# A change to a kernel

A Trainium2 kernel in raw Bass. Each change is traced through the code before it is run; then its result is given, and at the end why.

## The inputs

From the reference program:

~~~python
D_MODEL = 1024
BATCH = 1
SEQ = 256
DEPTH = 2
POOL_WINDOWS = (2, 4, 8, 16)
N_POOL_GROUPS = len(POOL_WINDOWS)
POOL_WIDTH = D_MODEL // 2
POOL_GROUP = POOL_WIDTH // N_POOL_GROUPS
POOL_OUT_GROUP = D_MODEL // N_POOL_GROUPS
ATTN_HEADS = 8
HEAD_DIM = 64
ATTN_WIDTH = ATTN_HEADS * HEAD_DIM
MOBA_BLOCK = 256
MOBA_TOPK = 3
Q_CHUNK = 16
N_BRANCHES = 2
IN_WIDTH = POOL_WIDTH + 3 * ATTN_WIDTH + N_BRANCHES * D_MODEL
PEER_HEADS = 8
PEER_NKEYS = 128
PEER_EXPERTS = PEER_NKEYS * PEER_NKEYS
PEER_QDIM = 256
PEER_HALF = PEER_QDIM // 2
PEER_TOPK = 16
TOKEN_CHUNK = 128
EPS = 1e-6
kernel_name = "hybrid_pool_moba_peer_trunk"
_drawn_inputs = setup_inputs
def setup_inputs(seed: int = 0) -> dict:
    key = jax.random.key(seed)
    ks = jax.random.split(key, 14)
    f = jnp.float32
    nrm = lambda k_, shape, s: jax.random.normal(k_, shape, f) * s
    return {
        "x": nrm(ks[0], (BATCH, SEQ, D_MODEL), 1.0),
        "mix_norm": 1.0 + nrm(ks[1], (DEPTH, D_MODEL), 0.02),
        "w_in": nrm(ks[2], (DEPTH, D_MODEL, IN_WIDTH), D_MODEL ** -0.5),
        "w_pool": nrm(ks[3], (DEPTH, N_POOL_GROUPS, POOL_GROUP, POOL_OUT_GROUP), POOL_GROUP ** -0.5),
        "pool_scale": 1.0 + nrm(ks[4], (DEPTH, D_MODEL), 0.02),
        "w_attn_up": nrm(ks[5], (DEPTH, ATTN_WIDTH, D_MODEL), ATTN_WIDTH ** -0.5),
        "w_out": nrm(ks[6], (DEPTH, D_MODEL, D_MODEL), D_MODEL ** -0.5),
        "ffn_norm": 1.0 + nrm(ks[7], (DEPTH, D_MODEL), 0.02),
        "peer_wq": nrm(ks[8], (DEPTH, D_MODEL, PEER_HEADS * PEER_QDIM), D_MODEL ** -0.5),
        "peer_keys": nrm(ks[9], (DEPTH, 2, PEER_NKEYS, PEER_HALF), PEER_HALF ** -0.5),
        "peer_u": nrm(ks[10], (DEPTH, PEER_EXPERTS, D_MODEL), D_MODEL ** -0.5),
        "peer_v": nrm(ks[11], (DEPTH, PEER_EXPERTS, D_MODEL), PEER_HEADS ** -0.5),
        "final_norm": 1.0 + nrm(ks[12], (D_MODEL,), 0.02),
    }
def setup_inputs(seed=0):
    import zlib
    import numpy as np
    out = dict(_drawn_inputs(seed))
    spreads = {}
    factors = {}
    for name, (base, spread) in spreads.items():
        noise = np.random.default_rng([zlib.crc32(name.encode()), seed]).standard_normal(out[name].shape)
        drawn = base * np.exp(spread * noise) if base else spread * noise
        out[name] = __import__('jax').numpy.asarray(drawn.astype(out[name].dtype))
    for name, factor in factors.items():
        out[name] = (out[name] * factor).astype(out[name].dtype)
    return out
~~~

## The kernel

This version passes the check below. Parts that the changes do not touch are left out, as marked.

~~~python
from contextlib import ExitStack
from math import ceil
import numpy as np
import concourse.bass as bass
from concourse import mybir
F32 = mybir.dt.float32
U32 = mybir.dt.uint32
ALU = mybir.AluOpType
ACT = mybir.ActivationFunctionType
AX = mybir.AxisListType
P = 128
S = 256
NT = S // P
D = 1024
KC = D // P
HEADS, DH = 8, 64
WINDOWS = (2, 4, 8, 16)
NG = len(WINDOWS)
GOUT = D // NG
AW = HEADS * DH
NA = AW // P
PH, NK, TOPK = 8, 128, 16
NHP = 2 * PH
HK = PH * TOPK
EXPERTS = NK * NK
EPS = 1e-6
LOWEST = -3.0e38
MASKED = -1.0e30
BANK = 512
GELU_C = (2.0 / np.pi) ** 0.5
MIX_START = 3
CHUNK_TICKS = (5, 6, 7, 8, 9, 10, 12, 13, 14, 15, 17, 18, 20, 21, 23, 24, 25, 26, 31, 32.5, 34, 35.5,
               42, 45, 48, 51, 54, 57, 60, 63)
EASY = range(29, 46)
CW = 256
CHUNK = KC * CW
UPW = 512
C_Q, C_K, C_V, C_P, C_GATE = 0, 2, 4, 6, 8
C_UP = C_GATE + 8
C_OUT = C_UP + 2
C_PQ = C_OUT + 4
CHUNKS = C_PQ + 8
W_SLOTS = 2
HELD = 12
HELD_CHUNKS = range(C_UP, C_UP + HELD)
SLOT_CHUNKS = [c for c in range(CHUNKS) if c not in HELD_CHUNKS]
EARLY = C_UP
NEXT_CHUNKS = (C_K, C_K + 1, C_V, C_V + 1)
HEAD_PAIRS = [(hd, hd + 2) for hd in range(HEADS) if hd % 4 < 2]
HEAD_ORDER = [hd for heads in HEAD_PAIRS for hd in heads]
RING = 7
TICKS = HK // 2
DIAGS = 3
COLS = 16
NEVER = 1 << 30
DMA_SCRATCH = 2048
OUTS = 4
HALVED = 4
REACH = max(WINDOWS)
C_ID = 0
C_IOTA = C_ID + P
C_GAIN = C_IOTA + TOPK
C_DIST = C_GAIN + 2 * KC
C_SHORT = C_DIST + S
C_END = C_SHORT + NG * REACH
G_FFN, G_POOL, G_FINAL = 0, KC, 2 * KC
G_ROWS = 3 * KC
KEYS = 2 * NK
SIDE = KEYS + 2 * KC
def constants(gains):
    c = np.zeros((P, C_END), np.float32)
    c[:, C_GAIN:C_DIST] = gains
    c[:, C_ID:C_ID + P] = np.eye(P, dtype=np.float32)
    c[:, C_IOTA:C_GAIN] = np.arange(TOPK)
    q, k = np.arange(P)[:, None] + (NT - 1) * P, np.arange(S)[None, :]
    c[:, C_DIST:C_SHORT] = np.where(k <= q, k - q, MASKED)
    for g, w in enumerate(WINDOWS):
        c[:, C_SHORT + g * REACH:C_SHORT + (g + 1) * REACH] = w / np.minimum(np.arange(REACH) + 1, w)
    return c
def weight_chunks(w_in, w_attn_up, w_out, peer_wq):
    depth = w_in.shape[0]
    def cut(w, width):
        k = w.shape[1] // P
        return w.reshape(depth, k, P, -1, width).transpose(0, 3, 2, 1, 4).reshape(depth, -1, P, k * width)
    w_in = np.concatenate([w_in[:, :, AW:4 * AW], w_in[:, :, :AW], w_in[:, :, 4 * AW:]], axis=2)
    return np.concatenate([cut(w_in, CW), cut(w_attn_up, UPW), cut(w_out, CW), cut(peer_wq, CW)], axis=1)
def sides(mix_norm, ffn_norm, peer_keys):
    depth = mix_norm.shape[0]
    gains = np.stack([mix_norm, ffn_norm], axis=1).reshape(depth, 2 * KC, P).transpose(0, 2, 1)
    return np.concatenate([peer_keys.transpose(0, 3, 1, 2).reshape(depth, P, KEYS), gains], axis=2)
def gain_rows(ffn_norm, pool_scale, final_norm):
    depth = ffn_norm.shape[0]
    rows = np.stack([ffn_norm, pool_scale, np.broadcast_to(final_norm, ffn_norm.shape)], axis=1)
    return rows.reshape(depth, G_ROWS, P)
def build(nc, consts, chunks, uv, x, side, rows, w_pool, pool_scale, out):
    depth = side.shape[0]
    windows = depth * NT
    with ExitStack() as ctx:
        def sb(name, shape, dt=F32):
            return ctx.enter_context(nc.sbuf_tensor(name, shape, dt))
        def sem(name):
            return ctx.enter_context(nc.semaphore(name))
        cst = sb("cst", [P, C_END])
        ident = cst[:, C_ID:C_ID + P]
        iota16 = cst[:, C_IOTA:C_IOTA + TOPK]
        xs = sb("xs", [P, NT * D])
        tok = sb("tok", [P, D])
        hT = sb("hT", [P, KC, P])
        gains = sb("gains", [G_ROWS, P])
        beside = sb("beside", [P, SIDE])
        keysT = beside[:, 0:KEYS].rearrange("p (a n) -> p a n", a=2)
        first_gainT = cst[:, C_GAIN:C_DIST].rearrange("p (n k) -> p n k", n=2)
        later_gainT = beside[:, KEYS:].rearrange("p (n k) -> p n k", n=2)
        wpool = sb("wpool", [P, NG, GOUT])
        held = sb("held", [P, HELD, CHUNK])
        wring = sb("wring", [P, W_SLOTS, CHUNK])
        carry = sb("carry", [P, NG * REACH])
        carried = carry[:, :].rearrange("p (g n) -> p g n", n=REACH)
        v_sb = sb("v_sb", [P, NT * AW])
        kT = sb("kT", [P, NA, P])
        mix = sb("mix", [P, NG * (REACH + P)])
        qT = oT = mix[:, 0:NA * P].rearrange("p (a n) -> p a n", n=P)
        reached = mix[:, :].rearrange("p (g n) -> p g n", n=REACH + P)
        mT = reached[:, :, 0:P]
        stat = sb("stat", [P, 2, 3])
        warm = sb("warm", [P, 3])
        smax = sb("smax", [P, HEADS])
        ssum = sb("ssum", [P, HEADS])
        srec = sb("srec", [P, HEADS])
        sv = sb("sv", [P, 2, TOPK])
        si = sb("si", [P, 2, TOPK], U32)
        sif = sb("sif", [P, 2, TOPK])
        cv = sb("cv", [P, TOPK])
        ci = sb("ci", [P, TOPK], U32)
        cab = sb("cab", [P, 2, TOPK], U32)
        best = sb("best", [P, 2])
        cabf = sb("cabf", [P, 2, TOPK])
        picked = sb("picked", [P, 2, TOPK])
        cmax = sb("cmax", [P, 1])
        gsum = sb("gsum", [P, 1])
        prob = sb("prob", [P, HK])
        expert = sb("expert", [P, HK], U32)
        last_halves = sb("last_halves", [P, 2, HALVED], U32)
        half_ssq = sb("half_ssq", [P, 1])
        buf1 = sb("buf1", [P, 2 * D])
        gates = buf1[:, :]
        pqT = score = buf1[:, :].rearrange("p (a n) -> p a n", a=NHP)
        buf2 = sb("buf2", [P, HEADS * S])
        soft = softT = buf2[:, :].rearrange("p (h n) -> p h n", h=HEADS)
        later_kT = soft[:, HEAD_PAIRS[-1][0]:HEAD_PAIRS[-1][1] + 1:2, :]
        tmp = junk = buf2[:, 0:D]
        rinv_all = buf2[:, 0:P]
        merged = buf2[:, D:2 * D]
        mergedT = merged.rearrange("p (k n) -> p k n", n=P)
        ring = sb("ring", [P, RING, 2 * D])
        next_hT_made = ring[:, 0, D:2 * D].rearrange("p (k n) -> p k n", n=P)
        next_hT = buf1[:, D:2 * D].rearrange("p (k n) -> p k n", n=P)
        dots = sb("dots", [P, COLS])
        half_p = sb("half_p", [P, COLS])
        sq = sb("sq", [P, 2])
        arg = sb("arg", [P, 2])
        th = sb("th", [P, 2])
        wgt = sb("wgt", [P, COLS])
        diag = sb("diag", [P, DIAGS, P])
        gelu_bias = sb("gelu_bias", [P, 1])
        banks = [ctx.enter_context(nc.psum_tensor(f"bank{i}", [P, BANK], F32)) for i in range(6)]
        ybank = [ctx.enter_context(nc.psum_tensor(f"ybank{i}", [P, BANK], F32)) for i in range(2)]
        row_landed = [sem(f"row_landed{i}") for i in range(RING)]
        last_v_landed = [sem(f"last_v_landed{i}") for i in range(HALVED)]
        held_landed = [sem(f"held_landed{i}") for i in range(HELD)]
        w_landed = [sem(f"w_landed{i}") for i in range(W_SLOTS)]
        early_landed = [sem(f"early_landed{i}") for i in range(1, RING)]
        gain_spread = sem("gain_spread")
        next_moved = sem("next_moved")
        x_in = [sem(f"x_in{t}") for t in range(NT)]
        ident_in = sem("ident_in")
        tables_in = sem("tables_in")
        side_in = sem("side_in")
        gains_in = sem("gains_in")
        scale_in = sem("scale_in")
        wpool_in = sem("wpool_in")
        out_in = sem("out_in")
        w_used = sem("w_used")
        bank_full = sem("bank_full")
        a_done, v_done = sem("a_done"), sem("v_done")
        ssq_done = sem("ssq_done")
        rinv_done = sem("rinv_done")
        root_done = sem("root_done")
        rinv_copied = sem("rinv_copied")
        wpool_scaled = sem("wpool_scaled")
        smax_done = sem("smax_done")
        exp_done = sem("exp_done")
        srec_done = sem("srec_done")
        soft_done = sem("soft_done")
        merged_done = sem("merged_done")
        x_mixed = sem("x_mixed")
        p_copied = sem("p_copied")
        carry_made = sem("carry_made")
        cmax_done = sem("cmax_done")
        top_exp = sem("top_exp")
        prob_ready = sem("prob_ready")
        expert_ready = sem("expert_ready")
        dve_step = sem("dve_step")
        dot_done = sem("dot_done")
        act_step = sem("act_step")
        wgt_done = sem("wgt_done")
        diag_done = sem("diag_done")
        dve_summed = sem("dve_summed")
        pe_summed = sem("pe_summed")
        x_final = sem("x_final")
        gained = sem("gained")
        normed_a, normed_v = sem("normed_a"), sem("normed_v")
        bias_set = sem("bias_set")
        def gain_of(layer):
            return later_gainT if layer else first_gainT
        def x_of(tile):
            return xs[:, tile * D:(tile + 1) * D]
        def normed(t):
            return buf2[:, t * D:(t + 1) * D]
        def blocks(b):
            return b[:, :].rearrange("p (k n) -> p k n", n=P)
        def when(w, tick):
            return TICKS * (w - 1) + MIX_START + tick
        first_heads = [(-10, -8, -0.5), (1, 2, 3), (6, 7, 8), (9, 10, 11), (12, 13, 15), (17, 18, 20), (21, 23, 24),
                       (26, 27, 29)]
        later_heads = (46.5, 52, 57, 63, 68.5, 74, 79, 84)
        last_heads = (46.5, 52, 63, 70, 77, 84, 91, 98)
        first_queries = (-19, -17, 2, 3.5, 5, 6.5, 8, 9.5)
        second_queries = (9, 10)
        def chunk_tick(w, c):
            if w == 1 and c < C_K:
                return when(w, second_queries[c])
            return when(w, CHUNK_TICKS[c])
        def after_queries(w, tick):
            return when(w, tick + 4 if w == 1 else tick)
        def query_tick(w, h):
            return when(w, CHUNK_TICKS[C_PQ + h]) if w else first_queries[h]
        def score_tick(w, h):
            return query_tick(w, h) + (2 if w else 1.5)
        def head_tick(w, h, step):
            if w == 0:
                return first_heads[h][step]
            return when(w, (last_heads if w == windows - 1 else later_heads)[h] + 2 * step)
        shared = {ceil(chunk_tick(w, c)) for w in range(1, windows) for c in range(CHUNKS)
                  if w > 1 or c not in NEXT_CHUNKS}
        shared |= {when(w, n) for w in range(1, windows) for n in EASY} | {ceil(n) for n in first_queries}
        shared |= {TICKS * w for w in range(1, windows)}
        def rows_on_tensor(t):
            return (1,) if t in shared else (0, 1)
        def rows_on_vector(t):
            return tuple(r for r in range(2) if r not in rows_on_tensor(t))
        def experts_of(w, h):
            return PH * w + h + 3
        halved_from = windows * HK - HALVED
        def tensor_rows(t):
            return sum(len(rows_on_tensor(i)) for i in range(t))
        def vector_rows(t):
            return 2 * t - tensor_rows(t)
        def advance(running, tick):
            for mix in running:
                while mix[1] <= tick:
                    mix[1] = next(mix[0], NEVER)
        def streamed(mixes, stream_row):
            running = [[mix, -NEVER] for mix in mixes]
            advance(running, -1)
            for t in range(windows * TICKS):
                for r in range(2):
                    stream_row(t, r)
                    advance(running, t - (1 - r) / 2)
        job, reads, freed = {}, [], {}
        def early(w, c):
            return w == 0 and c < EARLY or w == 1 and c in NEXT_CHUNKS
        slot_order = [(w, c) for w in range(windows) for c in SLOT_CHUNKS if not early(w, c)]
        slot_turns = {use: n for n, use in enumerate(slot_order)}
        def early_place(w, c):
            if w == 0:
                return c % (RING - 1), c // (RING - 1)
            i = RING - 1 - len(NEXT_CHUNKS) + NEXT_CHUNKS.index(c)
            return i, len(range(i, EARLY, RING - 1))
        def norm_turn(m):
            return {1: 2, 2: 1}.get(m, m)
        def filled_bank(engine, w, name):
            engine.wait_ge(bank_full, job[w, name] + 1)
            return banks[job[w, name] % len(banks)]
        def read(w, name):
            done = reads[job[w, name]]
            return done, sum(d is done for d in reads[:job[w, name] + 1])
        def claimed(pe, w, name, reader):
            n = len(reads)
            job[w, name] = n
            reads.append(reader)
            if n >= len(banks):
                done = reads[n - len(banks)]
                pe.wait_ge(done, sum(d is done for d in reads[:n - len(banks) + 1]))
            return banks[n % len(banks)]
        def everywhere(pe, w, row, name):
            for n in range(2):
                b = claimed(pe, w, f"{name}{n}", v_done)
                for j in range(4):
                    r = row + 4 * n + j
                    ins = pe.matmul(b[:, j * P:(j + 1) * P], ident[0:G_ROWS, r:r + 1].to_broadcast([G_ROWS, P]),
                                    gains[:, :], start=True, stop=True)
                ins.then_inc(bank_full, 1)
        def tensor_mix(pe, w):
            tile, layer = w % NT, w // NT
            sources = tile + 1
            def claim(name, reader):
                return claimed(pe, w, name, reader)
            def filled(name, ins):
                ins.then_inc(bank_full, 1)
                return bank_full, job[w, name] + 1
            def turn(name, reader, lo, n, of=tile):
                b = claim(name, reader)
                for j in range(n):
                    ins = pe.transpose(b[:, j * P:(j + 1) * P], x_of(of)[:, (lo + j) * P:(lo + j + 1) * P], ident)
                filled(name, ins)
            def turn_mixed(n):
                lo, blocks_ = ((0, 4), (4, 2), (6, 2))[n]
                pe.wait_ge(x_mixed, OUTS * w + (lo + blocks_) // 2)
                turn(f"g{n}", a_done, lo, blocks_)
            def weights(c, width=CW, w=w):
                def split(rows):
                    return [rows[:, lo:lo + width] for lo in range(0, rows.shape[1], width)]
                if c in HELD_CHUNKS:
                    pe.wait_ge(held_landed[c - C_UP], 16 * (layer + 1))
                    return split(held[:, c - C_UP, :])
                if early(w, c):
                    i, before = early_place(w, c)
                    pe.wait_ge(early_landed[i], 16 * (before + 1))
                    return split(ring[:, i + 1, :])
                n = slot_turns[w, c]
                pe.wait_ge(w_landed[n % W_SLOTS], 16 * (n // W_SLOTS + 1))
                return split(wring[:, n % W_SLOTS, :])
            def through(c, ins, w=w):
                ins.then_inc(w_used, 1)
                freed[w, c] = (w_used, sum(s is w_used for s, _ in freed.values()) + 1)
            def due(c):
                return query_tick(w, c - C_PQ) if c >= C_PQ else chunk_tick(w, c)
            def rows_by(c, name, reader):
                yield due(c)
                b = claim(name, reader)
                for m in range(2):
                    if m:
                        yield due(c + 1)
                    wt = weights(c + m)
                    for k in range(KC):
                        ins = pe.matmul(b[:, m * CW:(m + 1) * CW], hT[:, k, :], wt[k][:, :],
                                        start=(k == 0), stop=(k == KC - 1))
                    if m == 0:
                        through(c, ins)
                freed[w, c + 1] = filled(name, ins)
            def cols_by(c, name, n, reader=a_done):
                yield due(c)
                b = claim(name, reader)
                for m in range(n):
                    if m:
                        through(c + m - 1, ins)
                        yield due(c + m)
                    wt = weights(c + m)
                    for half in range(2):
                        lo = half * P
                        for k in range(KC):
                            if c == C_Q and m == half == 0 and k % 4 == 0:
                                pe.wait_ge(*read(w, f"h{k // 4}"))
                            ins = pe.matmul(b[:, m * CW + lo:m * CW + lo + P], wt[k][:, lo:lo + P], hT[:, k, :],
                                            start=(k == 0), stop=(k == KC - 1))
                freed[w, c + n - 1] = filled(name, ins)
            def next_keys_values():
                pe.wait_ge(next_moved, 1)
                b = claimed(pe, 1, "k", a_done)
                for m in range(2):
                    wt = weights(C_K + m, w=1)
                    for lo in range(0, CW, P):
                        for k in range(KC):
                            ins = pe.matmul(b[:, m * CW + lo:m * CW + lo + P], wt[k][:, lo:lo + P], next_hT[:, k, :],
                                            start=(k == 0), stop=(k == KC - 1))
                    if m == 0:
                        through(C_K, ins, w=1)
                ins.then_inc(bank_full, 1)
                freed[1, C_K + 1] = bank_full, job[1, "k"] + 1
                b = claimed(pe, 1, "v", a_done)
                for m in range(2):
                    wt = weights(C_V + m, w=1)
                    for k in range(KC):
                        ins = pe.matmul(b[:, m * CW:(m + 1) * CW], next_hT[:, k, :], wt[k][:, :],
                                        start=(k == 0), stop=(k == KC - 1))
                    if m == 0:
                        through(C_V, ins, w=1)
                ins.then_inc(bank_full, 1)
                freed[1, C_V + 1] = bank_full, job[1, "v"] + 1
            def first_query():
                wt = weights(C_PQ)
                sides = [claim(f"pq0{'ab'[r]}", a_done) for r in range(2)]
                for n, ks in enumerate((range(4), range(4, 6), range(6, KC))):
                    if n:
                        pe.wait_ge(*read(w, f"g{n}"))
                    for r in range(2):
                        for k in ks:
                            ins = pe.matmul(sides[r][:, 0:P], wt[k][:, r * P:(r + 1) * P], hT[:, k, :],
                                            start=(k == 0), stop=(k == KC - 1))
                        if n == 2:
                            freed[w, C_PQ] = filled(f"pq0{'ab'[r]}", ins)
                for r in range(2):
                    pe.wait_ge(*read(w, f"pq0{'ab'[r]}"))
                    filled(f"score0{'ab'[r]}", pe.matmul(claim(f"score0{'ab'[r]}", a_done)[:, 0:NK], pqT[:, r, :],
                                                         keysT[:, r, :], start=True, stop=True))
            yield after_queries(w, 3)
            if w == 0:
                pe.wait_ge(ident_in, 16)
            if w < NT:
                pe.wait_ge(x_in[w], 16)
            else:
                pe.wait_ge(x_final, 2 * (w - NT + 1))
            turn("h0", v_done, 0, 4)
            turn("h1", v_done, 4, 4)
            def spread_rinv(name, m):
                pe.wait_ge(root_done, norm_turn(m) + 1)
                b = claim(name, rinv_copied)
                filled(name, pe.matmul(b[:, 0:P], stat[:, 0, 2:3].to_broadcast([P, P]), ident, start=True, stop=True))
            spread_rinv("rinv", 2 * w)
            if w == 0:
                pe.wait_ge(x_in[1], 16)
                turn("next0", v_done, 0, 4, of=1)
                turn("next1", v_done, 4, 4, of=1)
            yield from cols_by(C_Q, "q", 2)
            if w == 0:
                spread_rinv("next_rinv", 2)
            if w != 1:
                yield from cols_by(C_K, "k", 2)
                yield from rows_by(C_V, "v", a_done)
            yield when(w, 11.5 if w == 1 else 11)
            pe.wait_ge(*read(w, "q" if w == 1 else "k"))
            for n, heads in enumerate(HEAD_PAIRS):
                b = claim(f"qk{n}", v_done)
                for m, hd in enumerate(heads):
                    o, c = (hd % 2) * DH, hd // 2
                    for s in range(sources):
                        its = later_kT[o:o + DH, c // 2, (c % 2) * P:(c % 2 + 1) * P] if s else kT[o:o + DH, c, :]
                        ins = pe.matmul(b[:, m * S + s * P:m * S + (s + 1) * P], qT[o:o + DH, c, :], its,
                                        start=True, stop=True)
                filled(f"qk{n}", ins)
            yield from cols_by(C_P, "p", 2, v_done)
            yield from cols_by(C_GATE, "gate0", 2)
            yield when(w, 16)
            if tile == 0 and layer:
                pe.wait_ge(gains_in, 16 * (layer + 1))
                everywhere(pe, w, G_POOL, "scale")
            yield from cols_by(C_GATE + 2, "gate1", 2)
            yield when(w, 19)
            pe.wait_ge(soft_done, HEADS * (w + 1))
            for hd in range(0, HEADS, 2):
                b = claim(f"soft{hd // 2}", a_done)
                for m in range(2):
                    for s in range(sources):
                        ins = pe.transpose(b[:, m * S + s * P:m * S + (s + 1) * P],
                                           soft[:, hd + m, s * P:(s + 1) * P], ident)
                filled(f"soft{hd // 2}", ins)
            yield when(w, 20)
            pe.wait_ge(*read(w, "p"))
            pe.wait_ge(wpool_scaled, layer + 1)
            for n in range(2):
                b = claim(f"pool{n}", v_done)
                for j in range(4):
                    g, lo = 2 * n + j // 2, (j % 2) * P
                    ins = pe.matmul(b[:, j * P:(j + 1) * P], wpool[:, g, lo:lo + P], mT[:, g, :],
                                    start=True, stop=True)
                filled(f"pool{n}", ins)
            yield from cols_by(C_GATE + 4, "gate2", 2)
            yield when(w, 23)
            pe.wait_ge(*read(w, "soft3"))
            b = claim("o", a_done)
            for hd in range(HEADS):
                o, c = (hd % 2) * DH, hd // 2
                for s in range(sources):
                    ins = pe.matmul(b[o:o + DH, c * P:(c + 1) * P],
                                    v_sb[:, s * AW + hd * DH:s * AW + (hd + 1) * DH],
                                    softT[:, hd, s * P:(s + 1) * P], start=(s == 0), stop=(s == sources - 1))
            filled("o", ins)
            yield from cols_by(C_GATE + 6, "gate3", 2)
            for n in range(2):
                yield due(C_UP + n)
                if n == 0:
                    pe.wait_ge(*read(w, "o"))
                wt, b = weights(C_UP + n, UPW), claim(f"up{n}", v_done)
                for j in range(4):
                    for c in range(NA):
                        ins = pe.matmul(b[:, j * P:(j + 1) * P], wt[c][:, j * P:(j + 1) * P], oT[:, c, :],
                                        start=(c == 0), stop=(c == NA - 1))
                freed[w, C_UP + n] = filled(f"up{n}", ins)
            for n in range(OUTS):
                if w == 0 and n == OUTS - 1:
                    turn_mixed(0)
                yield due(C_OUT + n)
                wt, b = weights(C_OUT + n), claim(f"out{n}", x_mixed)
                for k in range(KC):
                    if n == 0 and k % 4 == 0:
                        pe.wait_ge(merged_done, 2 * w + k // 4 + 1)
                    ins = pe.matmul(b[:, 0:CW], mergedT[:, k, :], wt[k][:, :], start=(k == 0), stop=(k == KC - 1))
                freed[w, C_OUT + n] = filled(f"out{n}", ins)
            yield when(w, 36.5)
            if w:
                turn_mixed(0)
            yield when(w, 38)
            turn_mixed(1)
            yield when(w, 39.5)
            turn_mixed(2)
            yield due(C_PQ)
            pe.wait_ge(*read(w, "g0"))
            if tile == 0:
                pe.wait_ge(side_in, 16 * (layer + 1))
            if w == 0:
                first_query()
            else:
                pe.wait_ge(*read(w, "g2"))
            for h in range(0 if w else 1, PH):
                yield from cols_by(C_PQ + h, f"pq{h}", 1)
                if w and h == PH - 3:
                    pe.wait_ge(gains_in, 16 * (layer + 1))
                    everywhere(pe, w, G_FFN, "gain")
                yield score_tick(w, h)
                pe.wait_ge(*read(w, f"pq{h}"))
                b = claim(f"score{h}", a_done)
                for r in range(2):
                    ins = pe.matmul(b[:, r * NK:(r + 1) * NK], pqT[:, 2 * h + r, :], keysT[:, r, :],
                                    start=True, stop=True)
                filled(f"score{h}", ins)
                if w == 0 and h == 1:
                    next_keys_values()
        def tensor_final(pe):
            yield TICKS * (windows - 1) + 46
            pe.wait_ge(gains_in, 16 * depth)
            everywhere(pe, windows, G_FINAL, "final")
        def tensor_row(pe, t, r):
            w, n = t // TICKS, t % TICKS
            if n == r == 0:
                pe.wait_ge(x_final, 2 * w)
            last = w == windows - 1
            if last and n == TICKS // 2 and r == 0:
                pe.wait_ge(x_mixed, OUTS * windows)
                pe.wait_ge(dve_summed, vector_rows(t))
                for m in range(2):
                    pe.matmul(ybank[m][:, :], ident, x_of(w % NT)[:, m * BANK:(m + 1) * BANK], start=False, stop=False)
            if r not in rows_on_tensor(t):
                return
            nth = tensor_rows(t) + rows_on_tensor(t).index(r)
            pe.wait_ge(diag_done, nth + 1)
            halved = 2 * t + r >= halved_from
            if halved:
                pe.wait_ge(last_v_landed[2 * t + r - halved_from], 16)
            for m in range(1 if halved else 2):
                rows_here = tensor_rows((w + 1) * TICKS) - (HALVED if last and m else 0)
                ins = pe.matmul(ybank[m][:, :], diag[:, nth % DIAGS, :],
                                ring[:, (2 * t + r) % RING, D + m * BANK:D + (m + 1) * BANK],
                                start=(nth == tensor_rows(w * TICKS)), stop=(nth == rows_here - 1))
            ins.then_inc(pe_summed, 1)
        def scalar_mix(act, w):
            tile, layer = w % NT, w // NT
            width = (tile + 1) * P
            def copy_out(name, dst, view=blocks, func=ACT.Copy, scale=1.0):
                act.activation(dst, view(filled_bank(act, w, name)), func, scale=scale).then_inc(a_done, 1)
            def flat(b):
                return b[:, :]
            def first(n):
                return lambda b: b[:, 0:n * P].rearrange("p (k n) -> p k n", n=P)
            def squares(n):
                act.activation(junk, x_of(tile), ACT.Square, accum_out=stat[:, n, 0:1]).then_inc(ssq_done, 1)
            def root(n):
                act.wait_ge(rinv_done, norm_turn(2 * w + n) + 1)
                act.activation(stat[:, n, 2:3], stat[:, n, 1:2], ACT.Sqrt).then_inc(root_done, 1)
                act.wait_ge(root_done, norm_turn(2 * w + n) + 1)
            def next_norm():
                act.wait_ge(x_in[1], 16)
                act.activation(gates[:, 0:D], x_of(1), ACT.Square, accum_out=stat[:, 0, 0:1]).then_inc(ssq_done, 1)
                act.wait_ge(bank_full, job[0, "rinv"] + 1)
                act.wait_ge(rinv_done, norm_turn(2) + 1)
                act.activation(stat[:, 0, 2:3], stat[:, 0, 1:2], ACT.Sqrt).then_inc(root_done, 1)
            def turned(n):
                b = filled_bank(act, w, f"g{n}")
                for j, k in enumerate((range(4), range(4, 6), range(6, 8))[n]):
                    ins = act.activation(hT[:, k, :], b[:, j * P:(j + 1) * P], ACT.Copy, scale=gain_of(layer)[:, 1, k:k + 1])
                ins.then_inc(a_done, 1)
            def gate(c):
                if w:
                    act.wait_ge(expert_ready, experts_of(w - 1, 2 * c + 1))
                copy_out(f"gate{c}", gates[:, c * BANK:(c + 1) * BANK], flat, ACT.Tanh, 0.5)
            def exps(n):
                for hd in HEAD_PAIRS[n]:
                    act.wait_ge(smax_done, HEADS * w + HEAD_ORDER.index(hd) + 1)
                    act.activation(soft[:, hd, 0:width], soft[:, hd, 0:width], ACT.Exp, bias=smax[:, hd:hd + 1],
                                   accum_out=ssum[:, hd:hd + 1]).then_inc(exp_done, 1)
            def normalise(lo):
                act.wait_ge(srec_done, w + 1)
                for hd in range(lo, lo + 2):
                    act.activation(soft[:, hd, 0:width], soft[:, hd, 0:width], ACT.Copy,
                                   scale=srec[:, hd:hd + 1]).then_inc(soft_done, 1)
            def soft_out(n):
                copy_out(f"soft{n}", softT[:, 2 * n:2 * n + 2, 0:width],
                         lambda b: b[:, :].rearrange("p (h n) -> p h n", n=S)[:, :, 0:width])
            if w == 0:
                act.activation(warm[:, 0:1], gelu_bias[:, :], ACT.Sqrt)
            def keys(w):
                if w % NT == 0:
                    act.activation(kT[:, :, :], blocks(filled_bank(act, w, "k")), ACT.Copy).then_inc(a_done, 1)
                else:
                    act.activation(later_kT, filled_bank(act, w, "k")[:, :].rearrange("p (a n) -> p a n", n=S),
                                   ACT.Copy).then_inc(a_done, 1)
            def values(w):
                mine = v_sb[:, w % NT * AW:(w % NT + 1) * AW]
                act.activation(mine, filled_bank(act, w, "v")[:, :], ACT.Copy).then_inc(a_done, 1)
            if w != 1:
                yield when(w, 1)
                if w == 0:
                    act.wait_ge(x_in[0], 16)
                else:
                    act.wait_ge(x_final, 2 * (w - NT + 1))
                squares(0)
                yield when(w, 2)
                root(0)
                if w == 0:
                    next_norm()
            yield when(w, 11 if w == 1 else 8)
            copy_out("q", qT[:, :, :], scale=DH ** -0.5)
            if w != 1:
                yield when(w, 10)
                keys(w)
                yield when(w, 12)
                values(w)
            yield when(w, 14)
            exps(0)
            yield when(w, 14.5)
            exps(1)
            yield when(w, 15)
            if tile:
                act.wait_ge(carry_made, layer + 1)
                act.activation(reached[:, :, 0:REACH], carried, ACT.Copy)
            else:
                act.activation(carried, blocks(filled_bank(act, w, "p"))[:, :, P - REACH:], ACT.Copy
                               ).then_inc(carry_made, 1)
            act.activation(reached[:, :, REACH:], blocks(filled_bank(act, w, "p")), ACT.Copy).then_inc(p_copied, 1)
            exps(2)
            yield when(w, 15.5)
            exps(3)
            yield when(w, 16.5)
            normalise(0)
            yield when(w, 17)
            gate(0)
            yield when(w, 17.5)
            normalise(2)
            yield when(w, 18)
            normalise(4)
            yield when(w, 18.5)
            normalise(6)
            yield when(w, 20)
            gate(1)
            yield when(w, 20.5)
            soft_out(0)
            yield when(w, 21)
            soft_out(1)
            yield when(w, 21.5)
            soft_out(2)
            yield when(w, 22)
            soft_out(3)
            yield when(w, 23)
            gate(2)
            yield when(w, 24)
            copy_out("o", oT[:, :, :])
            yield when(w, 26)
            gate(3)
            yield when(w, 30)
            if w == 0:
                act.activation(warm[:, 1:2], gelu_bias[:, :], ACT.Sqrt)
            yield when(w, 38)
            if w == 0:
                act.wait_ge(ident_in, 16)
                act.wait_ge(merged_done, 2)
                act.wait_ge(*read(w, "next1"))
                act.activation(next_hT, next_hT_made, ACT.Copy).then_inc(next_moved, 1)
            elif tile == 0:
                act.wait_ge(side_in, 16 * (layer + 1))
            turned(0)
            yield when(w, 39)
            turned(1)
            yield when(w, 40.5)
            turned(2)
            yield when(w, 41)
            if w:
                act.wait_ge(x_mixed, OUTS * (w + 1))
                act.wait_ge(merged_done, 2 * (w + 1))
                if w == 1:
                    act.wait_ge(dot_done, 1)
                else:
                    act.wait_ge(*read(w - 1, "gain1"))
                squares(1)
            yield when(w, 43)
            if w == 0:
                copy_out("pq0a", pqT[:, 0:1, :], first(1))
                copy_out("pq0b", pqT[:, 1:2, :], first(1))
                root(1)
                copy_out("score0a", score[:, 0:1, :], first(1), scale=stat[:, 1, 2:3])
                copy_out("score0b", score[:, 1:2, :], first(1), scale=stat[:, 1, 2:3])
            else:
                root(1)
            for h in range(0 if w else 1, PH):
                yield score_tick(w, h) - (0 if w else 0.5)
                copy_out(f"pq{h}", pqT[:, 2 * h:2 * h + 2, :], first(2))
                yield score_tick(w, h) + (1 if w else 0.5)
                copy_out(f"score{h}", score[:, 2 * h:2 * h + 2, :], first(2), scale=stat[:, 1, 2:3])
                if w == 0 and h == 1:
                    top(act, 0, 0)
                    keys(1)
                    yield 1
                    values(1)
        def top(act, w, h):
            act.wait_ge(cmax_done, PH * w + h + 1)
            act.activation(prob[:, h * TOPK:(h + 1) * TOPK], cv[:, :], ACT.Exp, bias=cmax[:, 0:1],
                           accum_out=gsum[:, 0:1]).then_inc(top_exp, 1)
        def scalar_tops(act, w):
            for h in range(0 if w else 1, PH):
                yield head_tick(w, h, 1) + 0.5
                top(act, w, h)
        act_steps = [0]
        def act_stepped(ins):
            ins.then_inc(act_step, 1)
            act_steps[0] += 1
        def scalar_row(act, t, r):
            w, n = t // TICKS, t % TICKS
            c = (2 * t + r) % COLS
            if n % (TOPK // 2) == r == 0:
                act.wait_ge(prob_ready, PH * w + n // (TOPK // 2) + 1)
            act.wait_ge(dot_done, 2 * t + r + 1)
            act_stepped(act.activation(sq[:, r:r + 1], dots[:, c:c + 1], ACT.Square))
            act.activation(half_p[:, c:c + 1], dots[:, c:c + 1], ACT.Copy, scale=prob[:, 2 * n + r:2 * n + r + 1])
            act.wait_ge(act_step, act_steps[0])
            act_stepped(act.activation(arg[:, r:r + 1], sq[:, r:r + 1], ACT.Identity, scale=0.044715 * GELU_C,
                                       bias=gelu_bias[:, 0:1]))
            act.wait_ge(act_step, act_steps[0])
            act_stepped(act.activation(th[:, r:r + 1], arg[:, r:r + 1], ACT.Tanh, scale=dots[:, c:c + 1]))
            act.wait_ge(act_step, act_steps[0])
            ins = act.activation(wgt[:, c:c + 1], th[:, r:r + 1], ACT.Identity, scale=half_p[:, c:c + 1],
                                 bias=half_p[:, c:c + 1])
            if r in rows_on_vector(t):
                ins.then_inc(wgt_done, 1)
                return
            act_stepped(ins)
            nth = tensor_rows(t) + rows_on_tensor(t).index(r)
            act.wait_ge(act_step, act_steps[0])
            if nth >= DIAGS:
                act.wait_ge(pe_summed, nth - DIAGS + 1)
            act.activation(diag[:, nth % DIAGS, :], ident, ACT.Copy, scale=wgt[:, c:c + 1]).then_inc(diag_done, 1)
        steps = [0]
        def step(ins):
            ins.then_inc(dve_step, 1)
            steps[0] += 1
        def settle(dve):
            dve.wait_ge(dve_step, steps[0])
        def inverse_mean(dve, m):
            dve.wait_ge(ssq_done, norm_turn(m) + 1)
            mean = stat[:, m % 2, 1:2]
            step(dve.tensor_scalar(mean, stat[:, m % 2, 0:1], 1.0 / D, EPS, ALU.mult, ALU.add))
            settle(dve)
            dve.reciprocal(mean, mean).then_inc(rinv_done, 1)
# ... lines 762 to 764 left out
            def bank(name):
                return filled_bank(dve, w, name)
            def search(vals, idxs, data, each, eights):
                for lo in eights:
                    if lo:
                        for r in each:
                            step(dve.match_replace(data(r), vals(r)[:, 0:8], data(r), LOWEST))
                        settle(dve)
                    for r in each:
                        step(dve.max(vals(r)[:, lo:lo + 8], data(r)))
                    settle(dve)
                    for r in each:
                        step(dve.max_index(idxs(r)[:, lo:lo + 8], vals(r)[:, lo:lo + 8], data(r)))
                    settle(dve)
            def key_search(h, each=range(2), eights=(0,)):
                search(lambda r: sv[:, r, :], lambda r: si[:, r, :], lambda r: score[:, 2 * h + r, :], each, eights)
            def all_sums(sums, n):
                step(dve.tensor_tensor(sums, sv[:, 0, 0:n].unsqueeze(2).to_broadcast([P, n, n]),
                                       sv[:, 1, 0:n].unsqueeze(1).to_broadcast([P, n, n]), ALU.add))
                step(dve.tensor_copy(sif[:, :, 0:n], si[:, :, 0:n]))
                settle(dve)
            def places(n, bits):
                step(dve.tensor_scalar(cab[:, 0, 0:n], ci[:, 0:n], bits, None, ALU.logical_shift_right))
                step(dve.tensor_scalar(cab[:, 1, 0:n], ci[:, 0:n], 2 ** bits - 1, None, ALU.bitwise_and))
                settle(dve)
                step(dve.tensor_copy(cabf[:, :, 0:n], cab[:, :, 0:n]))
                settle(dve)
            def maximum():
                dve.tensor_scalar(cmax[:, :], cv[:, 0:1], -1.0, None, ALU.mult).then_inc(cmax_done, 1)
            def sum_search(h, eight):
                cand = score[:, 2 * h:2 * h + 2, :].rearrange("p a k -> p (a k)")
                if eight == 0:
                    all_sums(cand.rearrange("p (i j) -> p i j", i=TOPK), TOPK)
                    if PH * w + h:
                        dve.wait_ge(top_exp, PH * w + h)
                search(lambda r: cv[:, :], lambda r: ci[:, :], lambda r: cand, range(1), (eight,))
                if eight:
                    maximum()
                    places(TOPK, 4)
            def pick_side(a, lo, n, hot):
                best = hot.shape[2]
                these = slice(lo, lo + n)
                step(dve.tensor_tensor(hot, cabf[:, a, these].unsqueeze(2).to_broadcast([P, n, best]),
                                       iota16[:, 0:best].unsqueeze(1).to_broadcast([P, n, best]), ALU.is_equal))
                settle(dve)
                step(dve.tensor_tensor(hot, hot, sif[:, a, 0:best].unsqueeze(1).to_broadcast([P, n, best]),
                                       ALU.mult))
                settle(dve)
                step(dve.tensor_reduce(picked[:, a, these], hot, AX.X, ALU.add))
                settle(dve)
            def experts(h, lo, n):
                these = slice(lo, lo + n)
                step(dve.scalar_tensor_tensor(out=picked[:, 0, these], in0=picked[:, 0, these], scalar=float(NK),
                                              in1=picked[:, 1, these], op0=ALU.mult, op1=ALU.add))
                settle(dve)
                if w == windows - 1 and h == PH - 1:
                    for side in range(2):
                        step(dve.tensor_scalar(last_halves[:, side, :], picked[:, 0, TOPK - HALVED:TOPK], 2.0,
                                               float(2 * layer * EXPERTS + side), ALU.mult, ALU.add))
                    settle(dve)
                dve.tensor_scalar(expert[:, h * TOPK + lo:h * TOPK + lo + n], picked[:, 0, these],
                                  float(layer * EXPERTS), None, ALU.add).then_inc(expert_ready, 1)
            def one_hot(h):
                return score[:, 2 * h:2 * h + 2, :].rearrange("p a (k i) -> p (a k) i", i=TOPK)
# ... lines 829 to 844 left out
            def weigh_heads(h):
                mine = prob[:, h * TOPK:(h + 1) * TOPK]
                dve.wait_ge(top_exp, PH * w + h + 1)
                step(dve.reciprocal(gsum[:, :], gsum[:, :]))
                settle(dve)
                dve.tensor_scalar(mine, mine, gsum[:, 0:1], 0.5, ALU.mult, ALU.mult).then_inc(prob_ready, 1)
            def copy_rinv(name):
                dve.tensor_copy(rinv_all[:, :], bank(name)[:, 0:P]).then_inc(rinv_copied, 1)
                dve.wait_ge(*read(w, name))
            def norm_half(dst, name, half):
                b = bank(f"{name}{half}")
                for j in range(4):
                    k = 4 * half + j
                    ins = dve.scalar_tensor_tensor(out=dst[:, k, :], in0=b[:, j * P:(j + 1) * P],
                                                   scalar=gain_of(layer)[:, 0, k:k + 1], in1=rinv_all[:, :],
                                                   op0=ALU.mult, op1=ALU.mult)
                ins.then_inc(v_done, 1)
# ... lines 862 to 1008 left out
        def dot(dve, g):
            at = g % COLS
            dve.wait_ge(row_landed[g % RING], 16 * (g // RING + 1))
            dve.scalar_tensor_tensor(out=ring[:, g % RING, 0:D], in0=ring[:, g % RING, 0:D], scalar=1.0,
                                     in1=tok[:, :], op0=ALU.mult, op1=ALU.mult,
                                     accum_out=dots[:, at:at + 1]).then_inc(dot_done, 1)
        def weighted(dve, t, r):
            w, nth = t // TICKS, vector_rows(t) + rows_on_vector(t).index(r)
            dve.wait_ge(wgt_done, nth + 1)
            if nth > vector_rows(w * TICKS):
                dve.wait_ge(dve_summed, nth)
            else:
                dve.wait_ge(x_mixed, OUTS * (w + 1))
            total, c = x_of(w % NT), (2 * t + r) % COLS
            dve.scalar_tensor_tensor(out=total, in0=ring[:, (2 * t + r) % RING, D:2 * D], scalar=wgt[:, c:c + 1],
                                     in1=total, op0=ALU.mult, op1=ALU.add).then_inc(dve_summed, 1)
        def close(dve, w):
            dve.wait_ge(dve_summed, vector_rows(TICKS * (w + 1)))
            dve.wait_ge(pe_summed, tensor_rows(TICKS * (w + 1)))
            for m in range(2):
                part = x_of(w % NT)[:, m * BANK:(m + 1) * BANK]
                dve.tensor_tensor(part, part, ybank[m][:, :], ALU.add).then_inc(x_final, 1)
# ... lines 1031 to 1047 left out
        def vector_row(dve, t, r):
            w, n = t // TICKS, t % TICKS
            if r == 0:
                for was in rows_on_vector(t - 1) if t else ():
                    weighted(dve, t - 1, was)
                if n == 0:
                    hand_over(dve, w)
            dot(dve, 2 * t + r)
            if r and n == 0 and w:
                close(dve, w - 1)
        def final_scalar(act):
            act.wait_ge(x_final, 2 * (windows - 1))
            act.activation(gates[:, 0:D], x_of(0), ACT.Square, accum_out=stat[:, 0, 0:1]).then_inc(ssq_done, 1)
            yield TICKS * (windows - 1) + 50.5
            act.wait_ge(rinv_done, 2 * windows + 1)
            act.activation(stat[:, 0, 2:3], stat[:, 0, 1:2], ACT.Sqrt).then_inc(root_done, 1)
            act.wait_ge(root_done, 2 * windows + 1)
            act.wait_ge(gained, 1)
            act.activation(normed(0)[:, 0:BANK], normed(0)[:, 0:BANK], ACT.Copy,
                           scale=stat[:, 0, 2:3]).then_inc(normed_a, 1)
# ... lines 1068 to 1112 left out
        def first_final(part, due):
            yield due
            yield from part
        with nc.Block(no_gpsimd_drain=True) as block:
            @block.tensor
            def _(pe):
                streamed([tensor_mix(pe, w) for w in range(windows)] + [tensor_final(pe)],
                         lambda t, r: tensor_row(pe, t, r))
            @block.scalar
            def _(act):
                act.dma_start(cst[:, 0:C_DIST], consts[:, 0:C_DIST]).then_inc(ident_in, 16)
                act.dma_start(beside[:, :], side[0]).then_inc(side_in, 16)
                act.dma_start(gains[:, :], rows[0]).then_inc(gains_in, 16)
                act.wait_ge(bias_set, 1)
                streamed([mix(act, w) for w in range(windows) for mix in (scalar_mix, scalar_tops)]
                         + [first_final(final_scalar(act), TICKS * (windows - 1) + 48)],
                         lambda t, r: scalar_row(act, t, r))
                last_scalar(act)
            @block.vector
            def _(dve):
                dve.memset(gelu_bias[:, :], GELU_C).then_inc(bias_set, 1)
                streamed([vector_mix(dve, w) for w in range(windows)]
                         + [first_final(final_vector(dve), TICKS * (windows - 1) + 49)],
                         lambda t, r: vector_row(dve, t, r))
                close_last(dve)
                last_vector(dve)
# ... lines 1139 to 1193 left out
                def heads(layer):
                    sp.wait_ge(bank_full, job[NT * layer - 1, f"score{PH - 1}"] + 1)
                    sp.dma_start(beside[:, :], side[layer]).then_inc(side_in, 16)
                    sp.wait_ge(bank_full, job[NT * layer - 1, "gain1"] + 1)
                    sp.dma_start(gains[:, :], rows[layer]).then_inc(gains_in, 16)
# ... lines 1199 to 1228 left out
def kernel(**inputs):
# ... lines 1230 to 1245 left out
    for name, v in laid.items():
        v = np.ascontiguousarray(v)
        arrays[f"in_{name}"] = v
        args.append(nc.dram_tensor(f"in_{name}", v.shape, mybir.dt.from_np(v.dtype), kind="ExternalInput").ap())
    out = nc.dram_tensor("trunk_out", (1, S, D), F32, kind="ExternalOutput").ap()
# ... lines 1251 to 1254 left out
~~~

## The check

Each version is built for the chip and then run in the instruction-level simulator with its race detector on. The run must end, and the outputs must be finite and agree with the reference within bounds. A version can fail by a data race, a semaphore race, a deadlock, NaN or inf, wrong values, a read of memory that it has not written, or a refusal by the build. The simulator fills memory that was never written with NaN and refuses most reads of bytes that still belong to an earlier tile. The race detector takes semaphore waits and drains, with what follows from them, as order. Queue order serves between TensorE's matmuls and transposes, except in the row-tile case below; on another engine it does not order a compute instruction's write after an earlier compute instruction's read, whatever the distance. It also counts as data races, when nothing orders them, two engines on one PSUM bank and 32-partition quadrant, reads included; two matmuls from different row tiles of one tiling mode into one bank and quadrant; and two Pool instructions in which different Q7 cores both read or both write the same 16 partitions, the cores being counted from each operand's start partition. A wait on an engine's compute instruction covers its earlier compute instructions. Most reads of SBUF or PSUM bytes last written under another tensor's name are refused, padding included.

## Change 1, to the kernel above

~~~diff
--- before.py
+++ after.py
@@ -221,12 +221,12 @@
             return b[:, :].rearrange("p (k n) -> p k n", n=P)
         def when(w, tick):
             return TICKS * (w - 1) + MIX_START + tick
-        first_heads = [(-10, -8, -0.5), (1, 2, 3), (6, 7, 8), (9, 10, 11), (12, 13, 15), (17, 18, 20), (21, 23, 24),
-                       (26, 27, 29)]
+        first_heads = [(-10, -8, -0.5), (1, 2, 3), (6, 7.5, 9), (11, 12.5, 14), (15, 16.5, 18), (19, 20.5, 22),
+                       (23, 24.5, 26), (26.5, 28, 29)]
         later_heads = (46.5, 52, 57, 63, 68.5, 74, 79, 84)
         last_heads = (46.5, 52, 63, 70, 77, 84, 91, 98)
-        first_queries = (-19, -17, 2, 3.5, 5, 6.5, 8, 9.5)
-        second_queries = (9, 10)
+        first_queries = (-19, -17, 2.5, 5, 7, 9, 10.5, 12)
+        second_queries = (10, 11)
         def chunk_tick(w, c):
             if w == 1 and c < C_K:
                 return when(w, second_queries[c])
~~~

### Trace

1. The diff, in order.
 - `first_heads`: window 0, heads 2 to 7, new search/top/weigh ticks. It moves DVE work on `score`, `sv`, `cv`, and ACT `top`.
 - `first_queries`: heads 2 to 7 go from (2, 3.5, 5, 6.5, 8, 9.5) to (2.5, 5, 7, 9, 10.5, 12). It moves PE reads of `hT` and `wring`, claims of PSUM banks, ACT writes of `pqT`/`score`, and `shared`.
 - `second_queries`: (9, 10) to (10, 11). It moves window 1's C_Q chunks, with `when(1, n)` = n + 3, from ticks 12, 13 to 13, 14.

2. `first_heads`: does DVE search before ACT has supplied the scores? Score copies come at `query_tick + 1.5 + 0.5`: h2 4.5, h3 7, h4 9, h5 11, h6 12.5, h7 14. Searches start at 5.5, 10.5, 14.5, 18.5, 22.5, 26, all later. Head h's experts serve rows from tick 8h: head 2 is weighed at 9 against 16, head 7 at 29 against 56. `gate(3)` of window 1 sits at tick 29 and needs head 7, whose last step is still 29; the line of the experts' own tick is left out. No cycle appears in the printed lines.

3. `next_hT` is `buf1[:, D:2D]`, which is `pqT` rows 8 to 15, heads 4 to 7. ACT writes `pq4` at tick 8. Before it, ACT has run `keys(1)` and `values(1)`, whose `filled_bank` waits cover the matmuls that read `next_hT`. That reuse stays ordered.

4. `hT` across windows. PE runs window 1's `turn("h0")`, `turn("h1")` at `after_queries(1, 3)` = `when(1, 7)` = 10. Previously the last query was at 9.5, so `bank_full` of h0 on the in-order PE covered every query's read of `hT`. Now pq6 is at 10.5 and pq7 at 12, both after h0, h1 and `rinv` on PE. `norm_half` waits only for `bank(f"{name}{half}")` before writing `hT`, and `copy_rinv` for `rinv`; neither covers pq6 or pq7. The call site is left out, so an additional wait there cannot be excluded. This is a strong suspicion, not the sole basis.

5. The bank protocol. `claimed` appends to `reads` at claim time; `read` returns the number of entries with the same reader up to and including its own. It is right only if ACT increments `a_done` in the order PE claims. The new PE order near the boundary:
 - tick 12: pq7 claimed and filled.
 - tick 13: `cols_by(C_Q, "q", 2)` claims q and computes the first half, then yields `due(C_Q + 1)` = 14.
 - tick 13.5: PE waits for pq7's read, claims and fills score7.
 - tick 14: q's second half, filled.
 So the claims run pq7 = j, q = j+1, score7 = j+2. Before the change score7 was at 11 and q at 12, so they did not cross.

6. ACT's order: pq7 at `score_tick` - 0.5 = 13; score7 at 14; `copy_out("q", ...)` at `when(1, 11)` = 14. In `streamed`, `scalar_mix(0)` precedes `scalar_mix(1)`, so at tick 14 score7's copy comes first. Let pq7 bring `a_done` to A. Then score7's copy brings A+1 and q's brings A+2, whereas `read(1, "q")` gives A+1 and `read(0, "score7")` gives A+2.

7. Does this hang? ACT's score7 waits for `bank_full` ≥ j+3, which includes q's fill at PE tick 14. That fill needs hT, weights and no later ACT copy. It arrives, so ACT proceeds.

8. Next, PE at `when(1, 11.5)` = 14.5 runs `pe.wait_ge(*read(w, "q" if w == 1 else "k"))`, that is `a_done` ≥ A+1. Score7's copy meets it. PE then matmuls `qT[o:o + DH, c, :]` for qk0, while ACT's write of `qT` is not complete. Can another wait cover it? qk0 claims job j+3 and waits on job j-3, pq6; qk1 on score6, qk2 on pq7, qk3 on q, again at the value A+1. None requires A+2. `diag_done` and the row work for ticks up to 14.5 do contain ACT increments: `tensor_row(15, 0)` precedes tick 14.5 on PE and may wait for `diag_done` of row (15, 0).

9. That last point needs testing, since a wait on an ACT compute instruction covers its earlier compute instructions. `advance` at 14 follows row (14, 1), and 14.5 follows row (15, 0). On ACT, q's copy precedes row (15, 0)'s diag. `shared` contains 15? `ceil(chunk_tick)` for window 1 from C_P on: `when(1, 12)` = 15, yes; so `rows_on_tensor(15)` = (1,), and row (15, 0) goes to DVE. PE returns before any `diag_done` wait. The last PE wait is row (14, 1), whose diag ACT issues before tick 14's copies. Hence nothing orders the qk reads after the write of `qT`.

10. Weighing. The crossing of q and score7 leaves PE reading `qT` in SBUF unordered with ACT's write, on every schedule and from printed lines alone. The likely `hT` overwrite during pq6/pq7 is of the same kind and would be met earlier. Increments of `a_done` all come from ACT in order, so a data race is expected rather than a semaphore race; wrong values would be only its consequence.

Verdict before the run: it fails with a data race (chance of passing: 4 in 100).

### Result

The version failed with a data race.

~~~text
RaceCondition: Single-core race (core 0)
WRITE(hT) without proper synchronization with prior op READ(hT) which is PE instruction #572, but this WRITE is only synchronized with PE instructions through #561.
Prior Instruction I-755 :  PE Matmult out=[dt.float32@bank5_set+128:[[512, 128], [1, 128]]] in=[dt.float32@hT_set:[[1024, 128], [1, 128]], dt.float32@wring_set+128:[[4096, 128], [1, 128]]] start_tensor_calc=True stop_tensor_calc=False tile_size=(128, 128) tile_position=(0, 0) 
Current Instruction I-10475 : DVE TensorScalarPtr wait:S[bank_full]>=50 out=[dt.float32@hT_set:[[1024, 128], [1, 128]]] in=[dt.float32@bank1_set:[[512, 128], [1, 128]], dt.float32@cst_set+144:[[480, 128], [1, 1]], dt.float32@buf2_set:[[2048, 128], [1, 128]]] op0=AluOpType.mult reverse0=False op1=AluOpType.mult reverse1=False apply_transpose=False is_tensor_scalar_addr=False is_scalar_tensor_tensor=True is_tensor_tensor_scan=False negate_second_output=False 
~~~

## Trying a fix

Step 4: PE #572 starts `pq6`'s second half, reading `hT` block 0 and the slot-0 chunk and writing bank5 (job 53); #561 is window 1's `rinv`. The DVE write waits `bank_full` 50, `h0`. Finishing `first_queries` by 9.5 cures this and steps 5 to 8's crossing.

~~~diff
--- before.py
+++ after.py
@@ -226,5 +226,5 @@
         later_heads = (46.5, 52, 57, 63, 68.5, 74, 79, 84)
         last_heads = (46.5, 52, 63, 70, 77, 84, 91, 98)
-        first_queries = (-19, -17, 2.5, 5, 7, 9, 10.5, 12)
+        first_queries = (-19, -17, 2.5, 4, 5.5, 7, 8, 9.5)
         second_queries = (10, 11)
         def chunk_tick(w, c):
~~~

`pq7` at 9.5 again precedes window 1's `h0` at 10, so the bank waits cover every read of `hT`. `score7` falls at 11, before `q` at 13, and ACT keeps that order. The spread head searches and later second queries stay. Scores arrive before every search. The remaining risk is in left-out lines: the vector engine's head steps among window 1's work, and the loading schedule around `shared` and chunks at 13 and 14. Chance of passing: 82 in 100.

The patched version passed the check.

The pass confirms that the shortened schedule orders the reads and writes of `hT`; the patched version was not run on a chip. It cures the fault by order of issue, with no wait added. It gives up queries 6 and 7 at 10.5 and 12, back at 8 and 9.5, and part of the delay of 3 to 5. Raising the `tick + 4` of `after_queries` could also put the turns behind query 7. It would leave the crossing of `q` and `score7` in steps 5 to 8, and its effect on the left-out lines cannot be checked. The forecast's concerns about left-out lines were guesses.

## Why change 1 failed

The rule, from the check, is that a wait on a PE compute instruction covers that instruction and the earlier compute ones, never later ones. Before the change, query 7 at 9.5 stood ahead of window 1's turns at tick 10, so the wait for a turned bank covered every query's read of `hT`. A chip can be harmed: by the Trainium skill's architecture overview, engines run independently and unsynchronised access is a real hazard, so later queries could use the next tile's values.

The trace in hindsight. Step 4 decided it. Its call site was left out; the message settles that no other wait helps. Step 10 rested mainly on a second fault, the q/score7 crossing, rather than on this pair.

Step 8 has the job number j-3 right, but is false in "pq6; qk1 on score6, qk2 on pq7, qk3 on q, again at the value A+1". With pq7 at job 55, the jobs are score5 52, pq6 53, score6 54, so qk0 to qk3 wait on score5, pq6, score6 and pq7. None requires A+2, so the crossing still stands in the failing version, though no run reported it. The patched version lacks it: score7 is claimed at 11, before q at 13, and ACT copies score7 at 11.5, before q at 14.

To carry over. When a change delays readers of a buffer that another engine refills behind a counted PE wait, check that each delayed read is still issued on PE before the compute instruction whose count the refill waits for, or that another wait orders the refill after it.
